# A change to a kernel

A Trainium2 kernel in Tile. Each change is traced through the code before it is run; then its result is given, and at the end why.

## The inputs

From the reference program:

~~~python
D_MODEL = 1024
BATCH = 1
SEQ = 256
DEPTH = 2
HEAD_DIM = 64
MEM_DIM = D_MODEL // 4
MEM_HEADS = MEM_DIM // HEAD_DIM
MEM_LEN = 256
FOX_DIM = D_MODEL - MEM_DIM
FOX_HEADS = FOX_DIM // HEAD_DIM
CONV_DIM = D_MODEL - MEM_DIM
CONV_WIDTH = 31
Q_BLOCK = 128
D_FF = ((8 * D_MODEL // 3 + 127) // 128) * 128
N_EXPERTS = 8
TOP_K = 2
EXPERT_FF = 7 * D_MODEL // 2
EXPERT_BLOCK = 128
N_FOX = (DEPTH + 1) // 2
N_CONV = DEPTH // 2
EPS = 1e-6
NEG_INF = -1e30
DEPTH_2 = 1
CHUNK = 64
N_DIFF_HEADS = 4
N_SB_HEADS = 8
DIFF_WIDTH = N_DIFF_HEADS * 2 * HEAD_DIM
SB_WIDTH = N_SB_HEADS * HEAD_DIM
MIX_WIDTH = DIFF_WIDTH + SB_WIDTH
IN_WIDTH = 3 * MIX_WIDTH
D_FF_2 = 4 * D_MODEL
ROPE_THETA = 10000.0
NORM_EPS = 1e-6
N_MOD = 6
_drawn_inputs = setup_inputs
def setup_inputs(seed=0):
    out = dict(first_inputs(seed))
    for name, value in second_inputs(seed + 1).items():
        if name != "x":
            out[name + "_2"] = value
    return out
def setup_inputs(seed=0):
    import zlib
    import numpy as np
    out = dict(_drawn_inputs(seed))
    spreads = {}
    factors = {'norm_mix': 3.631,
     'norm_mem': 8.0,
     'g_mq': 8.0,
     'g_mk': 8.0,
     'fox_g_q': 8.0,
     'fox_g_k': 7.895,
     'conv_b_in': 3.987,
     'conv_dw_b': 3.052,
     'conv_ln_g': 4.541,
     'conv_ln_b': 5.178,
     'ada_b_2': 3.416,
     'mix_norm_g_2': 8.0,
     'lambda_q1_2': 8.0,
     'lambda_k1_2': 8.0,
     'lambda_k2_2': 8.0,
     'diff_subln_g_2': 158.892,
     'ffn_norm_g_2': 18.603,
     'final_norm_g_2': 23.795}
    for name, (base, spread) in spreads.items():
        noise = np.random.default_rng([zlib.crc32(name.encode()), seed]).standard_normal(out[name].shape)
        drawn = base * np.exp(spread * noise) if base else spread * noise
        out[name] = __import__('jax').numpy.asarray(drawn.astype(out[name].dtype))
    for name, factor in factors.items():
        out[name] = (out[name] * factor).astype(out[name].dtype)
    return out
~~~

## The kernel

This version passes the check below. Parts that the changes do not touch are left out, as marked.

~~~python
import math
from contextlib import ExitStack
import numpy as np
import concourse.bass as bass
import concourse.tile as tile
from concourse import mybir
from concourse._compat import with_exitstack
F32 = mybir.dt.float32
F32R = mybir.dt.float32r
BF = mybir.dt.bfloat16
I32 = mybir.dt.int32
U32 = mybir.dt.uint32
# ... lines 13 to 19 left out
T = 256
# ... lines 21 to 29 left out
class Ring:
    def __init__(self, slots):
        self.slots = list(slots)
# ... lines 33 to 37 left out
    def add(self, slots):
        self.slots = list(slots) + self.slots
    def drop(self, pool):
        self.slots = [s for s in self.slots if s[0] is not pool]
# ... lines 42 to 44 left out
class Stream:
# ... lines 46 to 48 left out
        self.tiles = {}
# ... lines 50 to 99 left out
    def grow(self, pool, n):
        self.hi.add([(pool, f"h{i}") for i in range(n)])
        self.lo.add([(pool, f"l{i}") for i in range(n)])
    def shrink(self, pool):
        self.hi.drop(pool)
        self.lo.drop(pool)
    def clear_of(self, pool):
        assert all(self.owner.get((pool, t), -1) < self.ndone for t in
                   [f"{a}{i}" for a in "hl" for i in range(8)])
# ... lines 109 to 111 left out
def two_blocks(tc, A, out, stop=None):
    nc = tc.nc
    top = ExitStack()
    const = top.enter_context(tc.tile_pool(name="const", bufs=1))
    keep = top.enter_context(tc.tile_pool(name="keep", bufs=1))
    ringA = top.enter_context(tc.tile_pool(name="ringA", bufs=1))
    hlA = top.enter_context(tc.tile_pool(name="hlA", bufs=1))
    psp = top.enter_context(tc.tile_pool(name="psp", bufs=1, space=PSUM))
    dram = top.enter_context(tc.tile_pool(name="dram", bufs=1, space=DRAM))
    top.enter_context(tc.manual_schedule())
    def bank(i, shape=(128, 512)):
        return psp.tile(list(shape), F32, name=f"b{i}", tag=f"b{i}", bufs=1)
    V, S, G, PE = nc.vector, nc.scalar, nc.gpsimd, nc.tensor
# ... lines 125 to 180 left out
    W = Stream(nc, specs, raw, Ring([(hlA, f"h{i}") for i in range(5)]),
# ... lines 182 to 184 left out
    growp = top.enter_context(tc.tile_pool(name="grow", bufs=2))
    def pool(es, name, bufs, side=None):
        return es.enter_context(tc.tile_pool(name=name, bufs=bufs, side=side, reuse_waits="tile"))
    def grow_load(ap, eng=None):
        g = growp.tile([128, D], F32, name="grow")
# ... lines 190 to 198 left out
    ident = const.tile([128, 128], F32, name="ident")
    V.tensor_scalar(ident, jp, 0.0, None, op0=OP.is_equal)
    identb = const.tile([128, 128], BF, name="identb")
    V.tensor_scalar(identb, jp, 0.0, None, op0=OP.is_equal)
    causal = const.tile([128, 128], BF, name="causal")
    V.tensor_scalar(causal, jp, 0.0, NEG, op0=OP.is_gt, op1=OP.mult)
# ... lines 205 to 240 left out
    dwc = const.tile([128, 6, 31], F32, name="dwc")
    def param_columns():
        b = bank(7)
        PE.transpose(b[:, 0:NR], prm, ident[0:NR, 0:NR])
        S.activation(P, b[:, 0:NR], AF.Copy)
        V.memset(gsc, 1.0)
        V.tensor_scalar(gsc[0:64, 0:1], P[0:64, R["fgq"]:R["fgq"] + 1], 0.125, None, op0=OP.mult)
        for i in range(2):
            V.tensor_scalar(gsc[0:64, 1 + i:2 + i], P[0:64, R[f"gmq{i}"]:R[f"gmq{i}"] + 1], 0.125,
                            None, op0=OP.mult)
# ... lines 251 to 259 left out
    def row_norm(src, dst, grow=None):
        ss = work.tile([128, 1], F32, name="ss", bufs=4)
        S.activation(dst, src, AF.Square, accum_out=ss)
# ... lines 263 to 270 left out
    def turn(src, n, th, tl, k0, tb, banks):
        for g in range(0, n, 4):
            m = min(4, n - g)
            b = bank(banks[(g // 4) % len(banks)])
            for j in range(m):
                PE.transpose(b[:, j * 128:j * 128 + 128], src[:, (g + j) * 128:(g + j) * 128 + 128], ident)
            v = b.rearrange("p (j t) -> p j t", t=128)[:, 0:m]
            sl = slice(tb * 128, tb * 128 + 128)
            split(v, th[:, k0 + g:k0 + g + m, sl], tl[:, k0 + g:k0 + g + m, sl])
    def mm3(o, xh, xl, wh, wl, first, last):
        PE.matmul(o, xh, wh, start=first, stop=False)
        PE.matmul(o, xl, wh, start=False, stop=False)
        PE.matmul(o, xh, wl, start=False, stop=last)
    def gemm_col(o, xt, n, tbs=(0, 1), outer=False):
        th, tl = xt
        nu = 8 // (4 if n == 256 else 2)
        na = 8 // nu
        def one(u, i, tb):
            wh, wl = u
            for kk in range(na):
                k = i * na + kk
                mm3(o[tb], th[:, k, tb * 128:tb * 128 + 128], tl[:, k, tb * 128:tb * 128 + 128],
                    wh[:, kk, :], wl[:, kk, :], k == 0, k == 7)
        if outer:
            us = W.take(nu)
            for tb in tbs:
                for i, u in enumerate(us):
                    one(u, i, tb)
                    if tb == tbs[-1]:
                        W.done(1)
                    yield
        else:
            for i in range(nu):
                u = W.take(1)[0]
                for tb in tbs:
                    one(u, i, tb)
                    if tb == tbs[-1]:
                        W.done(1)
                    yield
    def gemm_row(o, ht, chunks, first, last, outer=False, tbs=(0, 1)):
        th, tl = ht
        nch = len(chunks)
        def one(u, i, tb):
            wh, wl = u
            c = chunks[i]
            for n in range(2):
                mm3(o[tb][n], th[:, c, tb * 128:tb * 128 + 128], tl[:, c, tb * 128:tb * 128 + 128],
                    wh[:, 0, n * 512:n * 512 + 512], wl[:, 0, n * 512:n * 512 + 512],
                    first and i == 0, last and i == nch - 1)
        if outer:
            us = W.take(nch)
            for tb in tbs:
                for i, u in enumerate(us):
                    one(u, i, tb)
                    if tb == tbs[-1]:
                        W.done(1)
                    yield
        else:
            for i in range(nch):
                u = W.take(1)[0]
                for tb in tbs:
                    one(u, i, tb)
                    if tb == tbs[-1]:
                        W.done(1)
                    yield
    def run(g):
        for _ in g:
            pass
    class Bg:
        def __init__(self, g=None):
            self.g = g
        def pump(self, n=1):
            for _ in range(n):
                if self.g is None:
                    return
                try:
                    next(self.g)
                except StopIteration:
                    self.g = None
        def finish(self):
            while self.g is not None:
                self.pump()
    scr = top.enter_context(tc.tile_pool(name="scr", bufs=2))
    lv = ExitStack()
    xtp = [pool(lv, "xtp", 2)]
    def new_xt():
        return (xtp[0].tile([128, 8, T], F32R, name="xth"), xtp[0].tile([128, 8, T], F32R, name="xtl"))
    def norm_only(src, grow, xn=None):
        if xn is None:
            xn = scr.tile([128, D], F32, name="xn")
        row_norm(src, xn, grow)
        return xn
    def norm_turn(src, grow, xt, tb, banks):
        turn(norm_only(src, grow), 8, xt[0], xt[1], 0, tb, banks)
    def heads_stats(pss, nh):
        ss = work.tile([128, 16], F32, name="ssh")
        for i, ps in enumerate(pss):
            sq = work.tile([128, 512], F32, name="sq")
            S.activation(sq[:, 0:nh * 64], ps, AF.Square)
            V.reduce_sum(ss[:, i * nh:i * nh + nh], sq[:, 0:nh * 64].rearrange("p (h d) -> p h d", d=64),
                         axis=AX.X)
        return rstd(ss[:, 0:len(pss) * nh], len(pss) * nh, 64)
    def heads_apply(ps, r, nh, dst):
        V.tensor_tensor(dst, ps.rearrange("p (h d) -> p h d", d=64),
                        r[:, :, None].to_broadcast([128, nh, 64]), op=OP.mult)
    def run_with(g, hooks):
        i = 0
        for _ in g:
            i += 1
            if i in hooks:
                hooks[i]()
    def heads_turn(src, w, nh, gain, dst, tb, b):
        for j in range(nh):
# ... lines 384 to 390 stand in the diff
        PE.matmul(L[:, 0:n0], qT[0:kd, hq, 0:128], kT[0:kd, hq, 0:n0], start=True,
                  stop=causal_mask is None)
        if causal_mask is not None:
            PE.matmul(L[:, 0:128], identb, causal_mask, start=False, stop=True)
        PE.matmul(L[:, n0:n0 + 256], qT[0:kd, hq, 128:256], kT[0:kd, hq, 0:256], start=True,
                  stop=causal_mask is None)
        if causal_mask is not None:
            PE.matmul(L[:, n0 + 128:n0 + 256], identb, causal_mask, start=False, stop=True)
        cell = {}
        def stats():
            mx = work.tile([128, 2], F32, name="mx", bufs=3)
            V.reduce_max(mx[:, 0:1], L[:, 0:n0], axis=AX.X, negate=True)
            V.reduce_max(mx[:, 1:2], L[:, n0:n0 + 256], axis=AX.X, negate=True)
            p = cell["p"] = ap.tile([128, 512], F32, name="p", bufs=3)
            S.activation(p[:, 0:n0], L[:, 0:n0], AF.Exp, bias=mx[:, 0:1], accum_out=rinv[:, 0, ri:ri + 1])
            S.activation(p[:, n0:n0 + 256], L[:, n0:n0 + 256], AF.Exp, bias=mx[:, 1:2],
                         accum_out=rinv[:, 1, ri:ri + 1])
# ... lines 408 to 414 stand in the diff
            (copy or V.tensor_copy)(pT[:, 0:nb * 128], b[:, 0:nb * 128])
            def third():
                n = n0 // 128
                for tb, js in ((0, range(n)), (1, range(n, n + 2))):
                    js = list(js)
                    for i, j in enumerate(js):
                        PE.matmul(O[tb][:, oc:oc + vw], pT[:, j * 128:j * 128 + 128],
# ... lines 422 to 435 stand in the diff
            nc.sync.dma_start(m[:, tb], A["mem"][0, tb * 128:tb * 128 + 128])
        return g, [m[:, 0], m[:, 1]]
    def mem_norm(gr):
        r = []
        for m in gr[1]:
            ss = work.tile([128, 1], F32, name="ss", bufs=4)
            x = scr.tile([128, D], F32, name="xn")
            S.activation(x, m, AF.Square, accum_out=ss)
            r.append(rstd(ss, 1, D))
# ... lines 445 to 447 left out
    def mem_kv(i, o, mkT, mv, ap, Tb):
        r = heads_stats([o[tb][:, 0:256] for tb in range(2)], 4)
        for tb in range(2):
            S.activation(mv[:, tb], o[tb][:, 256:512], AF.Copy)
        def apply():
            kn = [ap.tile([128, 4, 64], F32, name="kn") for tb in range(2)]
            for tb in range(2):
                heads_apply(o[tb][:, 0:256], r[:, 4 * tb:4 * tb + 4], 4, kn[tb])
            def fin():
                for tb in range(2):
                    heads_turn(kn[tb], 64, 4, pc(f"gmk{i}", n=64), mkT, tb, bank(Tb[tb]))
            return fin
        return apply
    def mq_heads(i, o, mqT, ap, Tb):
        r = heads_stats(o, 4)
        def apply():
            qn = [ap.tile([128, 4, 64], F32, name="kn") for tb in range(2)]
            for tb in range(2):
                heads_apply(o[tb], r[:, 4 * tb:4 * tb + 4], 4, qn[tb])
            def fin():
                for tb in range(2):
# ... lines 469 to 490 stand in the diff
    ph = ExitStack()
    ap = pool(ph, "att", 2)
    a1 = pool(ph, "att1", 1)
    u0 = new_xt()
    mld = mem_load(0, a1.tile([128, 2, D], F32, name="memn"))
    xn0 = norm_only(h[:, 0], gmix0)
    W.run_ahead(2)
    xn1 = norm_only(h[:, 1], gmix0)
    turn(xn0, 8, u0[0], u0[1], 0, 0, [0, 1])
    qT = a1.tile([66, 12, T], F32, name="qT")
    kT = a1.tile([66, 12, T], F32, name="kT")
    vN = a1.tile([128, 2, 768], F32, name="vN")
    mqT = a1.tile([64, 4, T], F32, name="mqT")
    mkT = a1.tile([64, 4, T], F32, name="mkT")
    mv = a1.tile([128, 2, 256], F32, name="mv")
    dwr = [ap.tile([128, 512], F32, name="p", bufs=3) for i in range(2)]
    for i in range(2):
        nc.sync.dma_start(dwr[i][0:31, 0:384], A["conv_dw"][0, :, i * 384:i * 384 + 384])
    cs = a1.tile([128, 2, 12], F32, name="cs")
    ncs = a1.tile([128, 2, 12], F32, name="ncs")
    rinv = op_.tile([128, 2, 16], F32, name="rinv", bufs=1)
# ... lines 512 to 514 left out
    g = gemm_col([o[0][:, 0:268], o[1][:, 0:268]], u0, 268, outer=True)
    for i in range(4):
        next(g)
    turn(xn1, 8, u0[0], u0[1], 0, 1, [2, 3])
    run(g)
    for tb in range(2):
        V.tensor_tensor(lf[:, tb], o[tb][:, 0:12], bfx, op=OP.add)
    st_ = {}
    st_["mq"] = mq_heads(0, [o[tb][:, 12:268] for tb in range(2)], mqT, ap, (6, 7))
    V.scalar_tensor_tensor(lt, lf, -1.0, lf, op0=OP.mult, op1=OP.max)
    S.activation(lt, lt, AF.Exp, scale=-1.0)
    S.activation(lt, lt, AF.Ln, bias=onec)
# ... lines 527 to 532 stand in the diff
        PE.matmul(cb[:, 12:24], ones, lf[:, 0], start=True, stop=False)
# ... lines 534 to 547 stand in the diff
        qas = []
        for tb in range(2):
            qa = ap.tile([128, 8, 66], F32, name="qa")
            G.memset(qa[:, :, 64:66], 1.0)
            if qh[1]:
                G.tensor_copy(qa[:, 0:qh[1], 65], cs[:, tb, qh[0]:qh[0] + qh[1]])
            if kh[1]:
                G.tensor_copy(qa[:, qh[1]:nh, 64], ncs[:, tb, kh[0]:kh[0] + kh[1]])
            qas.append(qa)
# ... lines 557 to 559 left out
        def fin():
            for tb in range(2):
                qa = qas[tb]
                for g in range(0, nh, 4):
                    b = bank(6 + (g // 4) % 2)
                    if g < qh[1]:
                        heads_turn(qa[:, g:g + 4], 66, 4, gsc[0:66, 0:1], qT[:, qh[0] + g:qh[0] + g + 4], tb, b)
                    else:
                        heads_turn(qa[:, g:g + 4], 66, 4, P[0:66, R["fgk"]:R["fgk"] + 1],
                                   kT[:, kh[0] + g - qh[1]:kh[0] + g - qh[1] + 4], tb, b)
# ... lines 570 to 673 stand in the diff
        lv.close()
        top.close()
# ... lines 676 to 686 stand in the diff
        return dump()
    def ffn(xt, width, gated, t1, finish, tick=lambda: None, free=lambda b: None, near_end=lambda: None):
        with ExitStack() as es:
            fp = pool(es, "ffn", 2)
            acc = [[bank(4), bank(5)], [bank(6), bank(7)]]
# ... lines 692 to 694 left out
            def ticked(g):
                for _ in g:
                    tick()
            for fi, (c0, n) in enumerate(bl):
                gv = [bank(rot)[:, 0:n], bank(rot + 1)[:, 0:n]]
                g = gemm_col(gv, xt, n, outer=fi == 0)
                if fi == 0:
                    for i in range(2 if n == 256 else 4):
                        next(g)
                    t1()
# ... lines 705 to 708 left out
                if gated:
                    r2 = (rot + 2) % 4
                    gv = [bank(r2)[:, 0:n], bank(r2 + 1)[:, 0:n]]
                    ticked(gemm_col(gv, xt, n))
# ... lines 713 to 715 left out
                if prev is not None:
                    ticked(gemm_row(acc, prev[0], list(range(prev[1] // 128)), prev[2], False))
                ht = (fp.tile([128, 4, T], F32R, name="hth"), fp.tile([128, 4, T], F32R, name="htl"))
                for tb in range(2):
                    turn(hn[tb], n // 128, ht[0], ht[1], 0, tb, [(rot if gated else 2) + tb])
# ... lines 721 to 723 left out
            g = gemm_row(acc, prev[0], list(range(prev[1] // 128)), False, True, outer=True)
            for i in range(prev[1] // 128):
                next(g)
            finish(acc, 0)
            run(g)
            finish(acc, 1)
    colsA = const.tile([128, 48], F32, name="colsA")
    ad = ExitStack()
# ... lines 732 to 742 left out
    def ada():
        for j in range(12):
            m = adp.tile([128, 512], F32, name="adm", bufs=3)
            for k in range(8):
                t = ada_t[2 * j + k // 4][:, k % 4]
                if k == 0:
                    S.activation(m, t, AF.Copy, scale=cs2[:, 0:1])
                else:
                    V.scalar_tensor_tensor(m, t, cs2[:, k:k + 1], m, op0=OP.mult, op1=OP.add)
# ... lines 752 to 756 left out
                yield
    def ada_sum(bk):
# ... lines 759 to 761 left out
        b = bank(bk)
# ... lines 763 to 770 left out
    adg = Bg(ada())
    u1 = new_xt()
# ... lines 773 to 775 left out
    def fin0(acc, tb):
        residual(acc, tb)
        xs[tb] = norm_only(h[:, tb], gmix1)
    def adtick():
        nt_[0] += 1
        for _ in range(2 if nt_[0] % 8 == 0 else 1):
            if len(ada_acc) < 3:
                adg.pump(1)
        if adg.g is None and "ld" not in m1_:
            m1_["ld"] = mem_load(1, adp.tile([128, 4, 512], F32, name="adw").rearrange(
                "p a (b n) -> p (a b n)", b=1).rearrange("p (t d) -> p t d", t=2))
    def adfree(bk):
        ada_sum(bk)
        left[0] -= 1
        if left[0] == 0:
            adg.finish()
            ada_sum(bk)
            V.tensor_tensor(colsA, colsA, P[:, R["adab"]:R["adab"] + 48], op=OP.add)
# ... lines 794 to 796 left out
            b = bank(bk)
            for i in range(2):
                PE.transpose(b[0:8, i * 128:i * 128 + 128], colsA[:, 16 + 24 * i:24 + 24 * i], ident)
            S.activation(gr, b[0:8, 0:256].rearrange("p (a b) -> p a b", a=2), AF.Copy)
            for i in range(2):
                nc.sync.dma_start(gd[8 * i:8 * i + 8], gr[:, i])
    def turn_mem():
        nonlocal gmix1
        m1_["t"] = new_xt()
        for tb in range(2):
            turn(m1_["x"][tb], 8, m1_["t"][0], m1_["t"][1], 0, tb, [2 * tb, 2 * tb + 1])
        gmix1 = grow_load(A["norm_mix"][1])
    ffn(z0, FFN_W, True, t1, fin0, adtick, adfree, turn_mem)
    ad.close()
    if stop == "ffn":
        for tb in range(2):
            turn(xs[tb], 8, u1[0], u1[1], 0, tb, [0, 1])
        return dump()
    ph = ExitStack()
    cp = pool(ph, "conv", 1)
    ap = pool(ph, "att2", 2)
    mkT = cp.tile([64, 4, T], F32, name="mkT")
    mqT = cp.tile([64, 4, T], F32, name="mqT")
    mv = cp.tile([128, 2, 256], F32, name="mv")
    rinv = cp.tile([128, 2, 4], F32, name="rinv")
    om = [bank(4), bank(5)]
    run_with(gemm_col(om, m1_["t"], 512), {3: lambda: turn(xs[0], 8, u1[0], u1[1], 0, 0, [2, 3])})
    turn(xs[1], 8, u1[0], u1[1], 0, 1, [2, 3])
# ... lines 825 to 829 left out
    def diagonals(c):
        diag[c] = []
        for w in range(PT[c]):
            d = ap.tile([128, 128], F32, name="dh", bufs=33)
            S.activation(d, ident, AF.Copy, scale=dwc[:, c, w:w + 1])
            diag[c].append(d)
            yield
    def pe_taps(c):
        b = tapb
        for w, d in enumerate(diag.pop(c)):
            if w % 4 == 3:
                yield
            PE.matmul(b[:, c % 2 * T:c % 2 * T + T], d, uT[:, c, w:w + T], start=w == 0, stop=w == PT[c] - 1)
        return b
    def dve_taps(c):
        v2 = ap.tile([128, T], F32, name="v2")
        for w in range(PT[c], 31):
            wc = dwc[:, c, w:w + 1]
            d = vT[:, c] if (w - PT[c]) % 2 == 0 else v2
            if w == PT[c]:
                V.tensor_scalar(d, uT[:, c, w:w + T], wc, pc("dwb", c), op0=OP.mult, op1=OP.add)
            elif w == PT[c] + 1:
                V.tensor_scalar(d, uT[:, c, w:w + T], wc, None, op0=OP.mult)
            else:
                V.scalar_tensor_tensor(d, uT[:, c, w:w + T], wc, d, op0=OP.mult, op1=OP.add)
            yield
        V.tensor_tensor(vT[:, c], vT[:, c], v2, op=OP.add)
# ... lines 857 to 863 stand in the diff
    heads = Bg()
    def conv_in(c, tick):
        b = bank(1 + c % 2)
        us = W.take(2)
        for half in range(2):
            cc = slice(half * 128, half * 128 + 128)
            ob = b[:, half * T:half * T + T]
            for i, (wh, wl) in enumerate(us):
                for kk in range(4):
                    k = i * 4 + kk
                    PE.matmul(ob, wh[:, kk, cc], th[:, k], start=k == 0, stop=False)
                    PE.matmul(ob, wh[:, kk, cc], tl[:, k], start=False, stop=False)
                    PE.matmul(ob, wl[:, kk, cc], th[:, k], start=False, stop=k == 7)
                if half:
                    W.done(1)
# ... lines 879 to 881 left out
        V.scalar_tensor_tensor(uT[:, c, 30:30 + T], b[:, 0:T], pc("bin", c), sg, op0=OP.add, op1=OP.mult)
    def tap_end(c, b):
        V.tensor_tensor(vT[:, c], vT[:, c], b[:, c % 2 * T:c % 2 * T + T], op=OP.add)
    dg = Bg(diagonals(0))
    conv_in(0, lambda: dg.pump(3))
    later = mem_kv(1, om, mkT, mv, ap, (7, 4))
    for c in range(6):
        dt = Bg(dve_taps(c))
        dg.finish()
        if c < 5:
            dg = Bg(diagonals(c + 1))
        def tick():
            dg.pump(3)
            dt.pump(3)
            heads.pump(1)
        if c + 1 == MQ_AT:
            o = [bank(5), bank(6)]
            for _ in gemm_col([o[0][:, 0:256], o[1][:, 0:256]], u1, 256):
# ... lines 900 to 902 left out
        if c + 1 == MQ_AT:
            later()
            later = mq_heads(1, [o[tb][:, 0:256] for tb in range(2)], mqT, ap, (7, 0))
        else:
            if c < MQ_AT:
                later = later()
# ... lines 909 to 915 stand in the diff
        if c + 1 == MQ_AT:
            later = later()
        if c >= MQ_AT:
            for x in ([c - 1] if c > MQ_AT else range(c)):
# ... lines 920 to 928 stand in the diff
    og = Bg(gemm_row(accc, mix, [6, 7], True, False))
    og.pump(2)
    PE.matmul(mean[:, 0:T], ones, vT[:, 5], start=False, stop=True)
    og.pump(1)
    b = bank(1)
    for g in range(0, 6, 2):
        V.scalar_tensor_tensor(vT[:, g:g + 2], mean[:, None, 0:T].to_broadcast([128, 2, T]), -1.0 / 768,
                               vT[:, g:g + 2], op0=OP.mult, op1=OP.add)
# ... lines 937 to 945 left out
    for tb in range(2):
        V.tensor_scalar(dg[:, tb * 128:tb * 128 + 128], ident, r[:, tb:tb + 1], None, op0=OP.mult)
    b = bank(2)
    PE.matmul(b[:, 0:T], ones, dg, start=True, stop=True)
    for g in range(0, 6, 2):
# ... lines 951 to 953 left out
        split(vT[:, g:g + 2], mix[0][:, g:g + 2], mix[1][:, g:g + 2])
    ph.close()
    rb = ExitStack()
    m1 = pool(rb, "moe1", 1, "right")
    ringB = pool(rb, "ringB", 1, "right")
    zN = m1.tile([128, 2, D], F32, name="zN")
    W.raw.add([(ringB, f"r{i}") for i in range(NB)])
    W.until, W.until_pool = moe_end, [ringB]
    W.issue()
    zT = new_xt()
# ... lines 964 to 966 left out
    wrh = m1.tile([128, 8, 8], F32R, name="wrh")
    wrl = m1.tile([128, 8, 8], F32R, name="wrl")
    split(wr, wrh, wrl)
    iota = m1.tile([128, 256], F32, name="iota")
    G.iota(iota, pattern=[[1, 256]], base=0, channel_multiplier=0, allow_small_or_imprecise_dtypes=True)
# ... lines 972 to 978 stand in the diff
    lg = m1.tile([128, 2, 8], F32, name="lg")
    sel = m1.tile([128, 2, 8], F32, name="sel")
    gate = m1.tile([128, 2, 8], F32, name="gate")
    place = m1.tile([128, 2, 8], F32, name="place")
    mxi = m1.tile([128, 2, 8], U32, name="mxi")
# ... lines 984 to 988 left out
    for tb in range(2):
        for k in range(8):
            sl = slice(tb * 128, tb * 128 + 128)
            mm3(b[:, tb * 8:tb * 8 + 8], zT[0][:, k, sl], zT[1][:, k, sl], wrh[:, k], wrl[:, k], k == 0, k == 7)
    V.tensor_copy(lg, b[:, 0:16].rearrange("p (a e) -> p a e", a=2))
    for tb in range(2):
# ... lines 995 to 999 left out
    V.tensor_scalar(gg[:, :, 1], gg[:, :, 0], 1.0, None, op0=OP.add)
    V.reciprocal(gg[:, :, 1], gg[:, :, 1])
    V.tensor_tensor(gg[:, :, 2], gg[:, :, 0], gg[:, :, 1], op=OP.mult)
    for tb in range(2):
        V.tensor_scalar(sel[:, tb], iota[:, 0:8], mxf[:, tb, 0:1], None, op0=OP.is_equal)
        V.tensor_scalar(oh2[:, tb], iota[:, 0:8], mxf[:, tb, 1:2], None, op0=OP.is_equal)
    for tb in range(2):
        V.tensor_scalar(gate[:, tb], sel[:, tb], gg[:, tb, 1:2], None, op0=OP.mult)
        V.scalar_tensor_tensor(gate[:, tb], oh2[:, tb], gg[:, tb, 2:3], gate[:, tb], op0=OP.mult, op1=OP.add)
    V.tensor_tensor(sel, sel, oh2, op=OP.add)
# ... lines 1010 to 1013 left out
    V.scalar_tensor_tensor(place, b[:, 0:16].rearrange("p (a e) -> p a e", a=2), 1.0, sel,
                           op0=OP.add, op1=OP.mult)
    V.tensor_scalar(place, place, -1.0, None, op0=OP.add)
    lv.close()
    mo = ExitStack()
    mp = pool(mo, "moe", 2)
    if NC:
        ringC = pool(rb, "ringC", 1, "right")
        W.raw.add([(ringC, f"r{i}") for i in range(NC)])
        W.until_pool.append(ringC)
        W.issue()
    def gather(e, base):
        xe = (mp.tile([128, 8, 128], F32R, name="xeh"), mp.tile([128, 8, 128], F32R, name="xel"))
        p = mp.tile([128, 2, 128], F32, name="oneh")
        for tb in range(2):
            V.tensor_scalar(p[:, tb], iota[:, base:base + 128], place[:, tb, e:e + 1], None, op0=OP.is_equal)
# ... lines 1030 to 1038 left out
        for tb in range(2):
            PE.transpose(b[:, tb * 128:tb * 128 + 128], p[:, tb], ident)
        pt = mp.tile([128, 256], F32, name="ptok")
        S.activation(pt, b[:, 0:256], AF.Copy)
        return xe, pt
    def combine(e, acc, pt):
        y = scr.tile([128, D], F32, name="xn")
        for n in range(2):
            S.activation(y[:, n * 512:n * 512 + 512], acc[n], AF.Copy)
        i = 0
        for tb in range(2):
            for n in range(2):
# ... lines 1051 to 1054 left out
                V.scalar_tensor_tensor(hv, b, gate[:, tb, e:e + 1], hv, op0=OP.mult, op1=OP.add)
    def overflow():
        cnt = m1.tile([128, 8], F32, name="cnt")
        b = bank(0)
        for tb in range(2):
# ... lines 1060 to 1069 left out
        with tc.If(most > 128):
            for e in range(NE):
                xe, pt = gather(e, 128)
                acc = [bank(4), bank(5)]
                for fi, (c0, n) in enumerate(blocks(EXP_W)):
                    gu = []
                    for gi, nm in enumerate(("moe_w_gate", "moe_w_up")):
                        ob = bank(gi)
                        v = A[nm][0, e].rearrange("(k p) n -> p k n", p=128)
                        for k in range(0, 8, 2):
                            w = wt2()
                            nc.sync.dma_start(w, v[:, k:k + 2, c0:c0 + n])
                            for kk in range(2):
                                for part in range(2):
                                    PE.matmul(ob, xe[part][:, k + kk].bitcast(F32), w[:, kk],
                                              start=k + kk + part == 0, stop=k + kk + part == 8)
                        gu.append(ob)
# ... lines 1087 to 1105 left out
    for e in range(NE):
        xe = xes[e][0]
        for fi, (c0, n) in enumerate(bl):
# ... lines 1109 to 1120 left out
            if fi == 0:
                acc = [bank(4), bank(5)]
# ... lines 1123 to 1128 left out
    run(gemm_row([pacc], pht, list(range(4)), False, True, tbs=(0,)))
# ... lines 1130 to 1143 left out
    def mod_turn(i, xn, xt, tb, banks):
        sl = slice(tb * 128, tb * 128 + 128)
        for g in range(2):
            b = bank(banks[g])
            for j in range(4):
                PE.transpose(b[:, j * 128:j * 128 + 128], xn[:, (g * 4 + j) * 128:(g * 4 + j) * 128 + 128], ident)
            y = work.tile([128, 512], F32, name="sq")
            for j in range(4):
                k = g * 4 + j
                S.activation(y[:, j * 128:j * 128 + 128], b[:, j * 128:j * 128 + 128], AF.Identity,
                             scale=gcol[:, 8 * i + k:8 * i + k + 1], bias=colsA[:, 24 * i + k:24 * i + k + 1])
            yv = y.rearrange("p (j t) -> p j t", t=128)
            hv, lv_ = xt[0][:, g * 4:g * 4 + 4, sl], xt[1][:, g * 4:g * 4 + 4, sl]
            V.tensor_copy(hv, yv)
            V.tensor_tensor(lv_, yv, hv.bitcast(F32), op=OP.subtract)
# ... lines 1159 to 1196 left out
    def plain(o, tb, dst, scale):
        q = ap.tile([128, 512], F32, name="nat")
        S.activation(q, o, AF.Copy, scale=scale)
        def fin(bks):
            for g in range(2):
                heads_turn(q.rearrange("p (h d) -> p h d", d=64)[:, g * 4:g * 4 + 4], 64, 4, 1.0,
                           dst[:, g * 4:g * 4 + 4], tb, bank(bks[g]))
        return fin
    o = [bank(4), bank(5)]
    g = gemm_col(o, u2, 512, outer=True)
    for i in range(4):
        next(g)
    mod_turn(0, xn1, u2, 1, [2, 3])
# ... lines 1210 to 1212 left out
    run_with(gemm_col(o, u2, 512), {3: lambda: lq[0]([6, 7]), 5: lambda: lq[1]([6, 7])})
    lk = [plain(o[tb], tb, skT, 1.0) for tb in range(2)]
    o = [bank(0), bank(1)]
    run_with(gemm_col(o, u2, 512), {3: lambda: lk[0]([6, 7]), 5: lambda: lk[1]([6, 7])})
    for tb in range(2):
        S.activation(sv[:, tb], o[tb], AF.Copy)
    def rotate(i, ob):
        for tb in range(2):
            pv = ob[tb].rearrange("p (h d) -> p h d", d=64)
# ... lines 1222 to 1228 left out
            V.tensor_tensor(dst, dst, t2, op=OP.add)
            yield
    def turn_diff(i, dst, bk):
        for tb in range(2):
            for g in range(2):
                heads_turn(dqk[i][:, tb].rearrange("p (h d) -> p h d", d=64)[:, g * 4:g * 4 + 4], 64, 4,
                           0.125 if i == 0 else 1.0, dst[:, g * 4:g * 4 + 4], tb, bank(bk[g]))
                yield
    dT = [None, None]
    def bg2():
        obq = [bank(6), bank(7)]
        yield from gemm_col(obq, u2, 512)
        ob = [bank(0), bank(1)]
        g = gemm_col(ob, u2, 512)
        next(g)
        yield
        r = rotate(0, obq)
        for _ in range(2):
            next(g)
            next(r)
            yield
        yield from g
        yield
        yield from rotate(1, ob)
        for i, nm in enumerate(("qa", "ka")):
            dT[i] = sp_.tile([64, 8, T], F32, name=nm, bufs=1)
            yield from turn_diff(i, dT[i], (0, 1))
    bg = Bg(bg2())
    mix2 = new_xt()
    O = []
    for g in range(2):
        Z, A1 = [], []
        for i in range(4):
# ... lines 1262 to 1268 left out
            Z.append(z)
# ... lines 1270 to 1273 left out
            A1.append(t)
        SPt = []
        for i in range(4):
            S.activation(A1[i], A1[i], AF.Ln, bias=onec)
            s_ = sp_.tile([128, 384], F32, name="spl")
            V.scalar_tensor_tensor(s_, Z[i][:, 0:384], 0.0, A1[i], op0=OP.max, op1=OP.add)
            SPt.append(s_)
# ... lines 1281 to 1288 left out
        if g == 0:
            O = [bank(6), bank(7)]
        for i in range(4):
            hh = 4 * g + i
            c = slice(hh * 64, hh * 64 + 64)
            PE.matmul(O[0][:, c], A1[i][:, 0:128], sv[:, 0, c], start=True, stop=True)
            PE.matmul(O[1][:, c], A1[i][:, 128:256], sv[:, 0, c], start=True, stop=False)
            PE.matmul(O[1][:, c], A1[i][:, 256:384], sv[:, 1, c], start=False, stop=True)
    bg.finish()
# ... lines 1298 to 1306 stand in the diff
        ob = [bank(0), bank(1)]
        yield from gemm_col(ob, u2, 512)
        yield
        for tb in range(2):
            S.activation(dv[:, tb], ob[tb], AF.Copy)
            yield
        acc2[0] = [bank(0), bank(1)]
        g = gemm_row(acc2, mix2, [4, 5, 6, 7], True, False, outer=True)
        sbg.append(g)
        for _ in range(4):
            next(g)
            yield
    bg = Bg(bg3())
    O2 = []
    def diff_job(hh):
        ps_, Ls = [], []
        def first():
            for m in range(2):
                L = bank(2 + 2 * (hh % 2) + m)
                q, k = dT[0][:, 2 * hh + m], dT[1][:, 2 * hh + m]
                PE.matmul(L[:, 0:128], q[:, 0:128], k[:, 0:128], start=True, stop=False)
                PE.matmul(L[:, 0:128], identb, chunkm, start=False, stop=True)
                PE.matmul(L[:, 128:384], q[:, 128:256], k, start=True, stop=False)
                PE.matmul(L[:, 256:384], identb, chunkm, start=False, stop=True)
                Ls.append(L)
        def stats():
            sm = work.tile([128, 2, 2], F32, name="sm2", bufs=3)
            for m in range(2):
                L = Ls[m]
                mx = work.tile([128, 2], F32, name="mx", bufs=3)
                V.reduce_max(mx[:, 0:1], L[:, 0:128], axis=AX.X, negate=True)
                V.reduce_max(mx[:, 1:2], L[:, 128:384], axis=AX.X, negate=True)
                p = sp_.tile([128, 384], F32, name="ab")
                S.activation(p[:, 0:128], L[:, 0:128], AF.Exp, bias=mx[:, 0:1], accum_out=sm[:, m, 0:1])
                S.activation(p[:, 128:384], L[:, 128:384], AF.Exp, bias=mx[:, 1:2], accum_out=sm[:, m, 1:2])
                ps_.append(p)
            return sm
        def weigh(sm):
            V.reciprocal(sm, sm)
            V.tensor_scalar(sm[:, 1], sm[:, 1], nlam[:, 0:1], None, op0=OP.mult)
            for tb, sl in ((0, slice(0, 128)), (1, slice(128, 384))):
                V.tensor_scalar(ps_[1][:, sl], ps_[1][:, sl], sm[:, 1, tb:tb + 1], None, op0=OP.mult)
                V.scalar_tensor_tensor(ps_[0][:, sl], ps_[0][:, sl], sm[:, 0, tb:tb + 1], ps_[1][:, sl],
                                       op0=OP.mult, op1=OP.add)
        def second():
            b = Ls[0]
            for x in range(3):
                PE.transpose(b[:, x * 128:x * 128 + 128], ps_[0][:, x * 128:x * 128 + 128], ident)
# ... lines 1355 to 1362 left out
        return first, stats, weigh, second, third
    dj = [diff_job(i) for i in range(4)]
    sms, wts = {}, {}
    for i in range(6):
# ... lines 1367 to 1370 left out
        if i == 0:
            for tb in range(2):
                bg.pump(1)
                turn(os_[tb], 4, mix2[0], mix2[1], 4, tb, [6 + tb])
# ... lines 1375 to 1385 left out
    acc2[1] = [bank(2), bank(3)]
    od = []
    for tb in range(2):
# ... lines 1389 to 1392 left out
        od.append(rstd(ss[:, 0:4], 4, 128))
    for tb in range(2):
        o_ = ap.tile([128, 512], F32, name="on")
# ... lines 1396 to 1401 left out
    for tb in range(2):
        turn(od[tb], 4, mix2[0], mix2[1], 0, tb, [4 + tb])
    ph.close()
    if stop in ("att2", "u2", "cols"):
        v = out[0].rearrange("(p a) d -> p (a d)", p=128)
        if stop == "att2":
            nc.sync.dma_start(v, mix2[0].bitcast(F32).rearrange("p a b -> p (a b)"))
        elif stop == "u2":
# ... lines 1410 to 1416 stand in the diff
    def gated_residual(acc, tb, gate_row):
        for n in range(2):
            t = work.tile([128, 512], F32, name="sq")
            sl = slice(n * 512, n * 512 + 512)
            V.tensor_tensor(t, acc[tb][n], gate_row[:, sl], op=OP.mult)
            V.tensor_tensor(h[:, tb, sl], h[:, tb, sl], t, op=OP.add)
    def gd_row(i):
        g = growp.tile([128, D], F32, name="grow")
        nc.gpsimd.dma_start(g, gd[8 * i:8 * i + 8].rearrange("a b -> (a b)")[None, :].to_broadcast([128, D]))
        return g
    f2 = new_xt()
# ... lines 1428 to 1434 stand in the diff
    gfin = grow_load(A["final_norm_g_2"], nc.gpsimd)
    def fin2(acc, tb):
        gated_residual(acc, tb, gf)
        xn = scr.tile([128, D], F32, name="xn")
        row_norm(h[:, tb], xn, gfin)
        nc.sync.dma_start(out[0, tb * 128:tb * 128 + 128], xn)
    ffn(f2, FF2_W, False, t1, fin2)
    lv.close()
    top.close()
# ... lines 1444 to 1456 left out
def kernel(**inputs):
# ... lines 1458 to 1460 left out
    from concourse import mybir as _mybir
    from concourse.bass_utils import run_bass_kernel_spmd as _run
    nc = _bacc.Bacc("TRN2", target_bir_lowering=False, num_devices=1)
    arrays, args = {}, {}
    for name, a in [(n, inputs[n]) for n in _INS] + list(consts().items()):
# ... lines 1466 to 1474 left out
~~~

## The check

Each version is built for the chip and then run in the instruction-level simulator with its race detector on. The run must end, and the outputs must be finite and agree with the reference within bounds. A version can fail by a data race, a semaphore race, a deadlock, NaN or inf, wrong values, a read of memory that it has not written, or a refusal by the build. The simulator fills memory that was never written with NaN and refuses most reads of bytes that still belong to an earlier tile. Tile gives a tile its slot at its first write; tiles of one tag take their slots in the order in which the code first writes them, while other ready work may be reordered; a deadlock over slots is found when the kernel is built.

## Change 1, to the kernel above

~~~diff
--- before.py
+++ after.py
@@ -384,7 +384,7 @@
             PE.transpose(b[0:w, j * 128:j * 128 + 128], src[:, j, 0:w], ident)
         S.activation(dst[0:w, :, tb * 128:tb * 128 + 128],
                      b[0:w].rearrange("p (j t) -> p j t", t=128)[:, 0:nh], AF.Copy, scale=gain)
-    def soft_head(ap, qT, kT, vv, kd, hq, causal_mask, Lb, Tb, O, oc, vcol, rinv, ri, vw=64,
+    def soft_head(ap, qT, kT, vv, kd, hq, causal_mask, Lb, O, oc, vcol, rinv, ri, vw=64,
                   copy=None):
         n0 = 128 if causal_mask is not None else 256
         L = bank(Lb)
@@ -408,7 +408,7 @@
             return second
         def second():
             nb = n0 // 128 + 2
-            b = bank(Tb)
+            b = L
             for j in range(nb):
                 PE.transpose(b[:, j * 128:j * 128 + 128], cell["p"][:, j * 128:j * 128 + 128], ident)
             pT = ap.tile([128, 512], F32, name="pT")
@@ -422,14 +422,14 @@
                                   vv[:, j - js[0], vcol:vcol + vw], start=i == 0, stop=i == len(js) - 1)
             return third
         return stats
-    def o_out(ap, O, rinv, h0, nh, xt, k0, tb, Tb, w=64):
+    def o_norm(ap, O, rinv, h0, nh, tb, w=64):
         n = nh * w
         V.reciprocal(rinv[:, tb, h0:h0 + nh], rinv[:, tb, h0:h0 + nh])
         o = ap.tile([128, 512], F32, name="on")
         V.tensor_tensor(o[:, 0:n].rearrange("p (h d) -> p h d", d=w),
                         O[tb][:, 0:n].rearrange("p (h d) -> p h d", d=w),
                         rinv[:, tb, h0:h0 + nh, None].to_broadcast([128, nh, w]), op=OP.mult)
-        turn(o, n // 128, xt[0], xt[1], k0, tb, [Tb])
+        return o
     def mem_load(i, m):
         g = grow_load(A["norm_mem"][i])
         for tb in range(2):
@@ -469,22 +469,22 @@
                     heads_turn(qn[tb], 64, 4, gsc[0:64, 1 + i:2 + i], mqT, tb, bank(Tb[tb]))
             return fin
         return apply
-    def pipeline(jobs, after={}):
+    def pipeline(jobs, lag, after={}):
         q2, q3 = [], []
         n = len(jobs)
-        for i in range(n + 3):
+        for i in range(n + lag + 1):
             if i < n:
                 st = jobs[i]()
                 yield
                 q2.append(st())
                 yield
-            if 0 <= i - 2 < n:
+            if 0 <= i - lag < n:
                 q3.append(q2.pop(0)())
                 yield
-            if 0 <= i - 3 < n:
+            if 0 <= i - lag - 1 < n:
                 q3.pop(0)()
-                if i - 3 in after:
-                    after[i - 3]()
+                if i - lag - 1 in after:
+                    after[i - lag - 1]()
                 yield
     po = ExitStack()
     op_ = pool(po, "atto", 2)
@@ -527,6 +527,13 @@
     def forget():
         V.scalar_tensor_tensor(lf, lf, 0.0, lt, op0=OP.min, op1=OP.subtract)
         st_["mq"] = st_["mq"]()
+    def columns():
+        param_columns()
+        b = bank(5)
+        for c in range(6):
+            PE.transpose(b[:, c * 32:c * 32 + 31], dwr[c // 3][0:31, c % 3 * 128:c % 3 * 128 + 128],
+                         ident[0:31, 0:31])
+        S.activation(dwc, b[:, 0:192].rearrange("p (c w) -> p c w", w=32)[:, :, 0:31], AF.Copy)
     def cumulate():
         cb = bank(4)
         PE.matmul(cb[:, 0:12], utri, lf[:, 0], start=True, stop=True)
@@ -534,14 +541,8 @@
         PE.matmul(cb[:, 12:24], utri, lf[:, 1], start=False, stop=True)
         V.tensor_copy(cs, cb[:, 0:24].rearrange("p (b h) -> p b h", b=2))
         V.tensor_scalar(ncs, cs, -1.0, None, op0=OP.mult)
-        param_columns()
-        b = bank(5)
-        for c in range(6):
-            PE.transpose(b[:, c * 32:c * 32 + 31], dwr[c // 3][0:31, c % 3 * 128:c % 3 * 128 + 128],
-                         ident[0:31, 0:31])
-        S.activation(dwc, b[:, 0:192].rearrange("p (c w) -> p c w", w=32)[:, :, 0:31], AF.Copy)
     o = [bank(2), bank(3)]
-    run_with(gemm_col(o, u0, 512), {2: forget, 5: cumulate, 7: lambda: st_["mq"]()})
+    run_with(gemm_col(o, u0, 512), {2: forget, 3: columns, 7: cumulate})
     def qk_block(o, qh, kh):
         nh = qh[1] + kh[1]
         r = heads_stats(o, 8)
@@ -570,104 +571,105 @@
         return apply, fin
     ap_, fin = qk_block(o, (0, 8), (0, 0))
     o = [bank(0), bank(1)]
-    run_with(gemm_col(o, u0, 512), {3: ap_, 6: fin})
+    run_with(gemm_col(o, u0, 512), {1: lambda: st_["mq"](), 4: ap_, 8: fin})
     ap_, fin = qk_block(o, (8, 4), (0, 4))
     mx_ = mem_norm(mld)
+    mT = new_xt()
     o = [bank(2), bank(3)]
-    run_with(gemm_col(o, u0, 512), {3: ap_, 6: fin})
+    def turn_mem0(tb):
+        turn(mx_[tb], 8, mT[0], mT[1], 0, tb, [4, 5])
+    run_with(gemm_col(o, u0, 512), {4: ap_, 6: lambda: turn_mem0(0), 8: fin})
     ap_, fin = qk_block(o, (0, 0), (4, 8))
-    mT = new_xt()
+    OO = {}
+    oT = []
+    acc0 = [[], []]
     def bg0():
         ob = [bank(0), bank(1)]
         yield from gemm_col(ob, u0, 512)
         for tb in range(2):
             S.activation(vN[:, tb, 0:512], ob[tb], AF.Copy)
-        for tb in range(2):
-            turn(mx_[tb], 8, mT[0], mT[1], 0, tb, [0, 1])
-            yield
-        ob = [bank(0), bank(1)]
-        obs = [ob[0][:, 0:256], ob[1][:, 0:256]]
+        obs = [bank(6)[:, 0:256], bank(7)[:, 0:256]]
         yield from gemm_col(obs, u0, 256)
+        yield
         for tb in range(2):
             S.activation(vN[:, tb, 512:768], obs[tb], AF.Copy)
         ob = [bank(0), bank(1)]
         yield from gemm_col(ob, mT, 512)
-        f = mem_kv(0, ob, mkT, mv, ap, (0, 1))
+        yield
+        f = mem_kv(0, ob, mkT, mv, ap, (6, 7))
         yield
         f = f()
-        for _ in range(3):
+        yield
+        yield
+        f()
+        while len(oT) < 3:
             yield
-        f()
+        yield
+        acc0[0] += [bank(0), bank(1)]
+        acc0[1] += [bank(6), bank(7)]
+        yield from gemm_row(acc0, oT[0], [0, 1, 2, 3], True, False, outer=True)
     bg = Bg(bg0())
     bg.pump(3)
+    turn_mem0(1)
     ap_()
     bg.pump(2)
-    O = [bank(4), bank(5)]
-    Lb, Tb = (2, 3), (6, 7)
-    OO = {}
     def O_of(half):
         if half not in OO:
             OO[half] = [bank(4), bank(5)]
         return OO[half]
     def fox_job(i):
-        return lambda: soft_head(ap, qT, kT, vN, 66, i, causal, Lb[i % 2], Tb[i % 2], O_of(i // 8), (i % 8) * 64,
+        return lambda: soft_head(ap, qT, kT, vN, 66, i, causal, 2 + i % 2, O_of(i // 8), (i % 8) * 64,
                                  i * 64, rinv, i)
     def mem_job(i):
-        return lambda: soft_head(ap, mqT, mkT, mv, 64, i, None, Lb[i % 2], Tb[i % 2], O_of(1), (4 + i) * 64,
+        return lambda: soft_head(ap, mqT, mkT, mv, 64, i, None, 2 + i % 2, O_of(1), (4 + i) * 64,
                                  i * 64, rinv, 12 + i)
     jobs = [fox_job(i) for i in range(12)] + [mem_job(i) for i in range(4)]
-    j3 = jobs[3]
+    j1 = jobs[1]
     def with_turns():
-        x = j3()
+        x = j1()
         fin()
         return x
-    jobs[3] = with_turns
-    step = [0]
-    def between():
-        step[0] += 1
-        if step[0] % 4 in (1, 3):
+    jobs[1] = with_turns
+    on = {}
+    def half0():
+        for tb in range(2):
+            on[tb] = o_norm(op_, OO[0], rinv, 0, 8, tb)
+    def half0_turn(tb):
+        if tb == 0:
+            oT.append(new_xt())
+        turn(on[tb], 4, oT[0][0], oT[0][1], 0, tb, [6 + tb])
+        oT.append(tb)
+    for i, _ in enumerate(pipeline(jobs, 1, {7: half0, 9: lambda: half0_turn(0), 10: lambda: half0_turn(1)})):
+        if i % 4 in (0, 2):
             bg.pump(1)
-    oT = []
-    def half0():
-        oT.append(new_xt())
-        o_out(op_, OO[0], rinv, 0, 8, oT[0], 0, 0, 6)
-        o_out(op_, OO[0], rinv, 0, 8, oT[0], 0, 1, 7)
-    for _ in pipeline(jobs, {7: half0}):
-        between()
     bg.finish()
     oT = oT[0]
     def residual(acc, tb):
         for n in range(2):
             V.tensor_tensor(h[:, tb, n * 512:n * 512 + 512], h[:, tb, n * 512:n * 512 + 512],
                             acc[tb][n], op=OP.add)
-    def out_proj(xt, order, add, norm, turned, base=4, pre=None, acc=None, grown=None):
-        if grown is None:
-            es = ExitStack()
+    def out_proj(xt, order, add, norm, turned, acc, bks, more=0):
+        es = ExitStack()
+        if more:
             hlB = pool(es, "hlB", 1, "right")
-            W.grow(hlB, 3)
-        else:
-            es, hlB = grown
-        first = acc is None
-        if first:
-            acc = [[bank(base), bank(base + 1)], [bank(base + 2), bank(base + 3)]]
-        t = 4 - base
-        g = gemm_row(acc, xt, order, first, True, outer=True)
+            W.grow(hlB, more)
+        g = gemm_row(acc, xt, order, False, True, outer=True)
         for i in range(len(order)):
-            if i == len(order) // 2 and pre is not None:
-                pre()
             next(g)
-        W.shrink(hlB)
+        if more:
+            W.shrink(hlB)
         add(acc, 0)
         x0 = norm(0)
         for i in range(min(5, len(order))):
             next(g)
-        turned(x0, 0, [t, t + 1])
+        turned(x0, 0, bks[0:2])
         run(g)
-        W.clear_of(hlB)
+        if more:
+            W.clear_of(hlB)
         es.close()
         add(acc, 1)
         x1 = norm(1)
-        return lambda: turned(x1, 1, [t + 2, t + 3])
+        return lambda: turned(x1, 1, bks[2:4])
     def dump():
         for tb in range(2):
             nc.sync.dma_start(out[0, tb * 128:tb * 128 + 128], h[:, tb])
@@ -676,11 +678,12 @@
     ph.close()
     z0 = new_xt()
     gffn0 = grow_load(A["norm_ffn"][0])
-    def half1():
-        for tb in range(2):
-            o_out(op_, OO[1], rinv, 8, 8, oT, 4, tb, 6 + tb)
-    t1 = out_proj(oT, list(range(8)), residual, lambda tb: norm_only(h[:, tb], gffn0),
-                  lambda x, tb, bk: turn(x, 8, z0[0], z0[1], 0, tb, bk), 0, half1)
+    for tb in range(2):
+        on[tb] = o_norm(op_, OO[1], rinv, 8, 8, tb)
+    for tb in range(2):
+        turn(on[tb], 4, oT[0], oT[1], 4, tb, [2 + tb])
+    t1 = out_proj(oT, [4, 5, 6, 7], residual, lambda tb: norm_only(h[:, tb], gffn0),
+                  lambda x, tb, bk: turn(x, 8, z0[0], z0[1], 0, tb, bk), acc0, (2, 3, 4, 5))
     po.close()
     if stop == "fox":
         t1()
@@ -857,7 +860,7 @@
     mix = new_xt()
     ob4 = bank(4)
     O = [ob4[:, 0:256], ob4[:, 256:512]]
-    jobs = [(lambda i=i: soft_head(ap, mqT, mkT, mv, 64, i, None, 5 + i % 2, 7, O, i * 64, i * 64, rinv, i,
+    jobs = [(lambda i=i: soft_head(ap, mqT, mkT, mv, 64, i, None, 5 + i % 3, O, i * 64, i * 64, rinv, i,
                                    copy=lambda o, x: S.activation(o, x, AF.Copy)))
             for i in range(4)]
     th, tl = u1
@@ -909,7 +912,7 @@
         if c == MQ_AT:
             later()
             mean = bank(0)
-            heads = Bg(pipeline(jobs))
+            heads = Bg(pipeline(jobs, 2))
         for _ in pe_taps(c):
             heads.pump(1)
             dt.pump(2)
@@ -920,9 +923,12 @@
                 PE.matmul(mean[:, 0:T], ones, vT[:, x], start=x == 0, stop=False)
         if c == 4:
             heads.finish()
+            on = []
             for tb in range(2):
+                on.append(o_norm(ap, O, rinv, 0, 4, tb))
                 dt.pump(3)
-                o_out(ap, O, rinv, 0, 4, mix, 6, tb, 5 + tb)
+            for tb in range(2):
+                turn(on[tb], 2, mix[0], mix[1], 6, tb, [5 + tb])
         dt.finish()
         tap_end(c, tapb)
     accc = [[bank(4), bank(5)], [bank(6), bank(7)]]
@@ -972,7 +978,7 @@
     ustr = m1.tile([128, 128], F32, name="ustr")
     V.tensor_scalar(ustr, jp, 0.0, None, op0=OP.is_gt)
     out_proj(mix, [0, 1, 2, 3, 4, 5], residual, lambda tb: norm_only(h[:, tb], gffn1, zN[:, tb]),
-             lambda x, tb, bk: turn(x, 8, zT[0], zT[1], 0, tb, bk), acc=accc)()
+             lambda x, tb, bk: turn(x, 8, zT[0], zT[1], 0, tb, bk), accc, (0, 1, 2, 3), 3)()
     if stop == "conv":
         rb.close()
         return dump()
@@ -1298,9 +1304,6 @@
     os_ = [ap.tile([128, 512], F32, name="on") for tb in range(2)]
     for tb in range(2):
         S.activation(os_[tb], O[tb], AF.Copy)
-    es = ExitStack()
-    hlB = pool(es, "hlB", 1, "right")
-    W.grow(hlB, 1)
     acc2 = [[], []]
     sbg = []
     def bg3():
@@ -1410,7 +1413,6 @@
             nc.sync.dma_start(v, u2[0].bitcast(F32).rearrange("p a b -> p (a b)"))
         else:
             nc.sync.dma_start(v[:, 0:48], colsA)
-        es.close()
         lv.close()
         top.close()
         return
@@ -1428,7 +1430,7 @@
     gm = gd_row(0)
     gf = gd_row(1)
     t1 = out_proj(mix2, [0, 1, 2, 3], lambda acc, tb: gated_residual(acc, tb, gm), mod_norm,
-                  lambda x, tb, bk: mod_turn(1, x, f2, tb, bk), 0, acc=acc2, grown=(es, hlB))
+                  lambda x, tb, bk: mod_turn(1, x, f2, tb, bk), acc2, (4, 5, 6, 7))
     if stop == "mix2":
         t1()
         return dump()
~~~

### Trace

1. The diff, in order.
   - `soft_head`: the transposes go into `b = L`; `Tb` is gone.
   - `o_out` becomes `o_norm`, which returns an `on` tile; the caller turns it.
   - `pipeline` takes `lag` (fox 1, conv 2).
   - `columns` moves from `cumulate` to hook 3 (banks 7, 5). The mq finish moves to hook 1 of the next gemm (banks 6, 7).
   - `mT` is written earlier, through banks 4, 5.
   - `bg0` uses banks 6, 7 for the 256-wide V block and ends with half of the output projection into `acc0` (banks 0, 1, 6, 7).
   - The key turns move from job 3 to job 1.
   - `out_proj` takes `acc`, `bks`, `more`; the fox and second-block calls lose `hlB`.
   - Conv heads use L banks 5, 6, 7.

2. `b = L` overwrites scores. Could a transpose land while `exp` still reads the bank? `S.activation(p[:, n0:n0 + 256], L[:, n0:n0 + 256], ...)` reads the same PSUM tile that `PE.transpose(b[:, ...])` writes. The dependency is on one named tile, so Tile sees the WAR, and it orders two engines on one bank even for disjoint columns. All transposes come after both reductions and both exponentials in the code. Each transpose is F32 to F32 in PSUM, 384 or 512 columns, within 2 KiB. Closed.

3. Fox L banks, lag 1. Job i writes `bank(2 + i % 2)` at iteration i, and `second(i)` runs at iteration i+1, with the copy to `pT` its last read. Job i+2 first writes that bank at iteration i+2. Job 0: bank 2 at iteration 0, last read at 1, reused at 2. Job 15: bank 3, `second` at 16, `third` at 17; `range(16 + 2)` ends at 17. No tile is needed after its successor's first write.

4. Conv, lag 2, banks 5, 6, 7, 5. Job 3 writes bank 5 at iteration 3; `second(0)` was at iteration 2. The three `p` slots hold jobs 0, 1, 2, and job 3's `p` comes after `second(0)`. `pT` has two slots and at most two are live. The mq finish (banks 7, 0) is called before `heads` is made, and its gemm tiles (5, 6) were read by the apply in the trip before. `mean` on bank 0 is written after that finish. Clean.

5. Hooks. A 512-wide `gemm_col` has nu = 4 and two tbs, so 8 yields; hook 8 fires. `columns` at 3 writes `gsc`, `P` and `dwc`; the mq finish reads `gsc` only in the next gemm, and the first `fin` at hook 8 reads it too. `cumulate` at 7 writes `cs` and `ncs` before `qk_block` copies them. `lf` and `lt` are settled by `forget` at 2. Does the two-slot `qa` overlap? Each `qk_block` fills its tiles after the previous `fin` has run. Ordered.

6. Numbering the yields of `bg0`: 1 to 8 are the V gemm. Pump 9 copies `vN[..., 0:512]` and starts the 256 block (yields 9 to 12), 13 is bare. Pump 14 copies `vN[..., 512:768]` and starts the memory gemm (14 to 21), 22 bare. Pump 23 is `mem_kv`, 24 the apply, 25 bare, 26 `f()`, which writes `mkT`. Then it waits for `len(oT) == 3`.

7. Pipeline yields: e0, e1 for i = 0; e2 to e4 for i = 1; then for i = 2 to 15, first at 5+4(i-2) and `third(k)` at 8+4k, for k up to 13. A pump follows each even e, and five were made before, so pump m runs after e = 2(m-6).
   - Pump 9 is at e6; `third(0)` at e8 reads `vN[..., 0:64]`. Written in time.
   - Pump 14 is at e16; `third(8)` at e40 reads column 512.
   - Pump 26 is at e40; job 12's first matmul at e45 reads `mkT`. `mv` came at e34, and `mqT` much earlier.
   - The key turns run inside job 1 at e2; heads 0 to 3 of `kT` were written before, head 4 is first read at e13.

8. Banks 6, 7: could users overlap? Key turns at e2, V block from e6 to e16, `mkT` turns at e40, `half0_turn(0)` at e44, `half0_turn(1)` at e48, `acc0[1]` from e58. Each earlier tile has had its last read first. Banks 0, 1: V gemm until pump 9, memory gemm until the apply at pump 24 (e36), `acc0[0]` from e50. Banks 4, 5: memory turns before the jobs, `OO[0]` from e8, read by `half0` at e36, `OO[1]` first written at e40. Its `bank(4)` call at e29 takes no slot. No cycle found.

9. `xtp` has two slots: `u0`, `mT`, then `oT`. `u0` is last read at pump 13 (e14), `oT` first written at e44. `z0` takes the slot of `mT`, last read near pump 22. At e48 `oT` is `[pair, 0, 1]`, so `bg0` continues with `oT[0]` the pair; `bg.finish()` runs before `oT = oT[0]`. Types agree.

10. The split accumulation. `gemm_row(acc0, oT[0], [0, 1, 2, 3], True, False, outer=True)` starts each of four banks at i = 0 and never stops it; `out_proj` continues with `first=False`, chunks 4 to 7, `stop` on the last. Does anything open a group in 0, 1, 6, 7 in between? The second-half turns use `[2 + tb]`, L uses 2, 3, O uses 4, 5. By the Trainium skill's PSUM page, a first matmul clears bits over its own bank only, so the partial sums survive. Weight unit order is unchanged: eight row units in sequence.

11. Ring slots. Fox now takes 4 units twice against the five `hlA` pairs; the old 8 at once needed the grown three. The conv call takes 6 and passes `more=3`. Second block: `bg3` takes 4, then `out_proj` takes 4. Six slots could not hold eight, so at least two of the first four were already done before the second take in the older version; five hold four, but the second take then needs at least three of the first four done. The `sbg` continuation and `Stream.take` are left out, so this is likely, but the printed counts do not show it.

12. After `out_proj`: `turned(x0, 0, (2, 3))` and the deferred `(4, 5)`. `OO[1]` was read by both `o_norm` calls before. `ffn` calls `bank(4)` for its `acc` before `t1()`, but `t1` writes first and slots go by first write. `acc0` banks are all read by `add` before `t1`. Second block and conv receive the bank numbers that the old formula gave. `on` has two slots in both pools, and each pair is turned before a third tile. SBUF does not grow, since two `hlB` pools vanish and `es.close()` went with its stack.

13. The forecast. No failing access was found. The riskiest new ones are the `mkT` write at e40 before the read at e45, and `acc0` left open while the last heads run; the pump count of step 7 and the bank lists of steps 8 and 10 close them. The remaining doubt is the unseen `Stream` with five slots. A pass is expected.

Verdict before the run: it passes the check (chance of passing: 87 in 100).

### Result

The version passed the check.

## Why change 1 passed

A near version deadlocked:

~~~text
DeadlockException: Deadlock detected!
Tile wraw_937 (needed by I-938, InstDMACopy from kernel.py::68) is waiting for a slot of tag 'r0' of pool 'ringA' (bufs=1); all of that tag's slots are held by wraw_607.
Tile b6_871 (needed by I-872, InstMatmult from kernel.py::384) is waiting for a slot of tag 'b6' (without tag= or offset=, a tile's tag is its name) of pool 'psp' (bufs=1); all of that tag's slots are held by b6_828.
If the tiles on a line above must be live at the same time, raise bufs= for their tag or give some of them another tag.
  line 1473, in kernel: with _tile.TileContext(nc) as tc:
~~~

From that version to this one:

~~~diff
--- before.py
+++ after.py
@@ -625,10 +625,10 @@
                                  i * 64, rinv, 12 + i)
     jobs = [fox_job(i) for i in range(12)] + [mem_job(i) for i in range(4)]
-    j3 = jobs[3]
+    j1 = jobs[1]
     def with_turns():
-        x = j3()
+        x = j1()
         fin()
         return x
-    jobs[3] = with_turns
+    jobs[1] = with_turns
     on = {}
     def half0():
~~~

The tightest place is banks 6 and 7 early in the pipeline, because each tag there has `bufs=1`. `bg0` opens `obs = [bank(6)[:, 0:256], bank(7)[:, 0:256]]` at pump 9 (e6) and empties them into `vN[:, tb, 512:768]` only at pump 14 (e16). The key turns also need the pair: `b = bank(6 + (g // 4) % 2)`. `jobs[1] = with_turns` runs them at e2, before the V block's first write.

With `jobs[3]` they ran at e9, between that first write and its last reader. The kernel uses `manual_schedule()`. The message names `b6_871`, a matmult from the `PE.transpose` in `heads_turn`, waiting while `b6_828` holds the slot. `b6_828` is likely the V block's tile, whose copy-out stands later in the code. The `ringA` `r0` wait is likely a consequence: weight units drain only as later matmuls run.

The deciding rule comes from the stated Tile behaviour, `manual_schedule()` and the message: a one-slot tag passes on only after the holder's last access, so where each engine keeps its written order, neither that access nor work that it depends on may stand behind the next tile's first write on an engine.

On a chip. No chip run of this version is shown, and a pass in the simulator leaves that open.

The trace in hindsight. The forecast was right. Step 8, using step 7's count, decided it: "Key turns at e2, V block from e6 to e16". Step 13 names `mkT` and `acc0` as riskiest, yet the near run broke on the order that step 8 had closed.

Step 9 is false in "`u0` is last read at pump 13 (e14)". The 256-wide block yields at pumps 9 to 12, so the last read is at pump 12 (e12), and pump 13 is the bare yield. The slot conclusion stands.

Step 11 rested on the left-out `Stream.take` and `sbg` continuation. The pass settles, for the build and simulator, that five slots suffice.

To carry over. When a background generator is moved onto PSUM banks with one slot each, number its pumps against the foreground jobs and check, for each tile that it opens there, that every other user of that bank falls wholly before the tile's first write or after its last read.
